# A change to a kernel

A Trainium2 kernel in raw Bass. Each change is traced through the code before it is run; then its result is given, and at the end why.

## The inputs

From the reference program:

~~~python
D_MODEL = 1024
BATCH = 1
SEQ = 256
DEPTH = 2
N_META = 16
A_HEADS = 8
A_HEAD_DIM = 64
KV_LATENT = 128
IDX_HEADS = 8
IDX_DIM = 64
TOPK_MAX = 256
Q_BLOCK = 128
R_HEADS = 4
R_QK_DIM = 64
R_V_DIM = 128
R_CHUNK = 128
ROPE_BASE = 10000.0
N_EXPERTS = 64
N_GROUPS = 8
TOP_GROUPS = 4
TOP_K = 8
D_EXPERT = 256
D_SHARED = 256
ROUTE_SCALE = 2.5
MOE_BLOCK = 128
DN_ALPHA = (2 * DEPTH) ** 0.25
DN_BETA = (8 * DEPTH) ** -0.25
EPS = 1e-6
IN_COLS = (A_HEADS * A_HEAD_DIM, KV_LATENT, IDX_HEADS * IDX_DIM, IDX_DIM, IDX_HEADS,
           R_HEADS * R_QK_DIM, R_HEADS * R_QK_DIM, R_HEADS * R_V_DIM, R_HEADS * R_V_DIM)
D_IN = sum(IN_COLS)
SPLIT_POINTS = tuple(int(v) for v in np.cumsum(IN_COLS)[:-1])
V_COL_START = SPLIT_POINTS[6]
V_COL_END = SPLIT_POINTS[7]
MIX_WIDTH = A_HEADS * A_HEAD_DIM + R_HEADS * R_V_DIM
kernel_name = "hymba_dsa_retnet_deepnorm_moe"
_drawn_inputs = setup_inputs
def setup_inputs(seed: int = 0) -> dict:
    key = jax.random.key(seed)
    ks = jax.random.split(key, 24)
    L = DEPTH
    def nrm(k, shape, scale):
        return jax.random.normal(k, shape, jnp.float32) * scale
    x = nrm(ks[0], (BATCH, SEQ, D_MODEL), 1.0)
    meta_tokens = nrm(ks[1], (N_META, D_MODEL), 1.0)
    w_in = nrm(ks[2], (L, D_MODEL, D_IN), D_MODEL ** -0.5)
    w_in = w_in.at[:, :, V_COL_START:V_COL_END].multiply(DN_BETA)
    w_uk = nrm(ks[3], (L, A_HEADS, A_HEAD_DIM, KV_LATENT), KV_LATENT ** -0.5)
    w_uv = nrm(ks[4], (L, A_HEADS, KV_LATENT, A_HEAD_DIM), KV_LATENT ** -0.5 * DN_BETA)
    kv_norm_w = 1.0 + nrm(ks[5], (L, KV_LATENT), 0.02)
    ret_norm_w = 1.0 + nrm(ks[6], (L, R_HEADS * R_V_DIM), 0.02)
    w_o = nrm(ks[7], (L, MIX_WIDTH, D_MODEL), MIX_WIDTH ** -0.5 * DN_BETA)
    ln1_g = 1.0 + nrm(ks[8], (L, D_MODEL), 0.02)
    ln1_b = nrm(ks[9], (L, D_MODEL), 0.02)
    w_router = nrm(ks[10], (L, D_MODEL, N_EXPERTS), D_MODEL ** -0.5)
    router_bias = nrm(ks[11], (L, N_EXPERTS), 0.01)
    w_gate = nrm(ks[12], (L, N_EXPERTS, D_MODEL, D_EXPERT), D_MODEL ** -0.5)
    w_up = nrm(ks[13], (L, N_EXPERTS, D_MODEL, D_EXPERT), D_MODEL ** -0.5)
    w_down = nrm(ks[14], (L, N_EXPERTS, D_EXPERT, D_MODEL), D_EXPERT ** -0.5 * DN_BETA)
    ws_gate = nrm(ks[15], (L, D_MODEL, D_SHARED), D_MODEL ** -0.5)
    ws_up = nrm(ks[16], (L, D_MODEL, D_SHARED), D_MODEL ** -0.5)
    ws_down = nrm(ks[17], (L, D_SHARED, D_MODEL), D_SHARED ** -0.5 * DN_BETA)
    ln2_g = 1.0 + nrm(ks[18], (L, D_MODEL), 0.02)
    ln2_b = nrm(ks[19], (L, D_MODEL), 0.02)
    return {"x": x, "meta_tokens": meta_tokens, "w_in": w_in, "w_uk": w_uk, "w_uv": w_uv,
            "kv_norm_w": kv_norm_w, "ret_norm_w": ret_norm_w, "w_o": w_o,
            "ln1_g": ln1_g, "ln1_b": ln1_b, "w_router": w_router, "router_bias": router_bias,
            "w_gate": w_gate, "w_up": w_up, "w_down": w_down,
            "ws_gate": ws_gate, "ws_up": ws_up, "ws_down": ws_down,
            "ln2_g": ln2_g, "ln2_b": ln2_b}
def setup_inputs(seed=0):
    import zlib
    import numpy as np
    out = dict(_drawn_inputs(seed))
    spreads = {}
    factors = {'kv_norm_w': 8.0, 'ret_norm_w': 3.068}
    for name, (base, spread) in spreads.items():
        noise = np.random.default_rng([zlib.crc32(name.encode()), seed]).standard_normal(out[name].shape)
        drawn = base * np.exp(spread * noise) if base else spread * noise
        out[name] = __import__('jax').numpy.asarray(drawn.astype(out[name].dtype))
    for name, factor in factors.items():
        out[name] = (out[name] * factor).astype(out[name].dtype)
    return out
~~~

## The kernel

This version passes the check below. Parts that the changes do not touch are left out, as marked.

~~~python
from contextlib import ExitStack
import numpy as np
import concourse.bass as bass
from concourse import mybir
F32 = mybir.dt.float32
I32 = mybir.dt.int32
ALU = mybir.AluOpType
ACT = mybir.ActivationFunctionType
AX = mybir.AxisListType.X
D = 1024
SEQ = 256
DEPTH = 2
META = 16
T = META + SEQ
A_HEADS, A_DIM, LAT = 8, 64, 128
I_HEADS = 8
N_SEL = min(256, SEQ // 4)
R_HEADS, R_QK, R_V = 4, 64, 128
# ... lines 19 to 23 left out
KC = D // 128
CHUNKS = [(0, 16), (16, 128), (144, 128)]
KEYS = [16, 144, 272]
# ... lines 27 to 29 left out
PAIRS = E // 2
# ... lines 31 to 46 left out
IN_COLS = [(1736, 2248), None, (640, 1152), (0, 512), (1224, 1736), (2248, 2760)]
# ... lines 48 to 50 left out
FIRST = [0, META]
def tally(rows):
    at, tables = 0, []
# ... lines 54 to 62 left out
PROJ_ORDER = [["v1", "v2", "v0", "ki", "ckv", "qi0", "qi1", "qi2", "qi3", "qa0", "qa1", "qa2", "qa3",
               "qk1", "qk2", "qk0"] + with_meta(l, ["g1", "g2"], "g0") for l in range(DEPTH)]
ON_DVE = ("ki", "qi1", "qi3")
PROJ = tally(PROJ_ORDER)
PROJ_ACT = tally([[n for n in row if n not in ON_DVE] for row in PROJ_ORDER])
# ... lines 68 to 76 stand in the diff
              (0, 0): {0: (6,), 1: (4, 5), 2: (2, 3)}, (1, 0): {1: (4, 5), 2: (2, 3)}}
TURNED = dict(zip(EVENTS, tally([[(n, half) for n in TURN_ORDER[e] for half in range(1 if n == 0 else 2)] for e in EVENTS])))
FEATURE_ACT = dict(zip(EVENTS, tally([[n for n in TURN_ORDER[e] if n for _ in range(1 if e == "start" else 4)]
# ... lines 80 to 91 left out
SUM_BANKS = [(4,), (0, 1), (2, 3)]
EXTRA_SUMS = [EXTRA * len(row) for row in SUM_ORDER]
SCORED = [3, 5]
SHARED = tally([[1, 2] + ([0] if l == 0 else []) for l in range(DEPTH)])
RET_ORDER = [[1, 2, 0], [1, 2]]
RET = tally(RET_ORDER)
# ... lines 98 to 104 stand in the diff
        [(2, h) for h in range(8)] + [(1, h) for h in range(8)]]
JOB_BASE = [0, 17]
# ... lines 107 to 112 stand in the diff
TENTH_AT = 384
def shape_constants():
    p = np.arange(128)
    c = {"ident": np.eye(128), "ones": np.ones((128, 128)), "alpha": ALPHA * np.eye(128)}
# ... lines 117 to 119 left out
    for n, (t0, w) in enumerate(CHUNKS):
# ... lines 121 to 136 left out
def decoder_kernel(nc, a, out):
    ctx = ExitStack()
    with ctx:
        def sb(name, shape, dt=F32):
            return ctx.enter_context(nc.sbuf_tensor(name, shape, dt))
        def sem(name):
            return ctx.enter_context(nc.semaphore(name))
        def per_layer(name):
            return [sem(f"{name}_{l}") for l in range(DEPTH)]
        bank = [ctx.enter_context(nc.psum_tensor(f"bank{i}", [128, 512], F32)) for i in range(8)]
# ... lines 147 to 153 left out
        ROWS_AT, FEATURES_AT, REGION_AT, REGION = 0, 3 * D, 3 * D + KC * T, 15232
        SMALL_AT = REGION_AT + REGION
# ... lines 156 to 158 left out
        region = arena[:, REGION_AT:SMALL_AT]
        ln_par = sb("ln_par", [128, 2, D])
        const = sb("const", [128, N_CONST])
        wuk, wuv, wr, retn_w = [arena[:, SMALL_AT + j * 512:SMALL_AT + (j + 1) * 512] for j in range(4)]
        wuk = wuk.rearrange("p (j c) -> p j c", j=4)
        wuv = wuv.rearrange("p (h d) -> p h d", h=8)
# ... lines 165 to 176 left out
        neg_max = sb("neg_max", [128, 17])
        row_sum = sb("row_sum", [128, 17])
        row_inv = sb("row_inv", [128, 17])
# ... lines 180 to 187 left out
        mx = carve([("qa", 4 * T), ("qi", 4 * T), ("kw", T), ("kd", T), ("ckvF", T), ("spare", 1360), ("ckv", 3 * 128),
                    ("ckvT", T), ("wi", 24), ("rot", 3 * 512), ("logit", 4 * T), ("v", 3 * 512), ("gate", 3 * 512),
                    ("rl", 2 * T), ("qk", 4 * T), ("lat", 8 * T), ("mask", 416), ("work", T)])
        qaT = mx["qa"].rearrange("p (b t) -> p b t", t=T)
        qiT = mx["qi"].rearrange("p (b t) -> p b t", t=T)
        kwT, kdT, ckvF = mx["kw"], mx["kd"], mx["ckvF"]
        ckv = mx["ckv"].rearrange("p (c f) -> p c f", c=3)
        ckvT = mx["ckvT"]
        wi = mx["wi"].rearrange("p (c h) -> p c h", c=3)
        rot = mx["rot"].rearrange("p (c f) -> p c f", c=3)
        rot_a, rot_b = mx["qk"][:, 0:512], mx["qk"][:, 512:1024]
        v_tok = mx["v"].rearrange("p (c f) -> p c f", c=3)
        gate = mx["gate"].rearrange("p (c f) -> p c f", c=3)
# ... lines 201 to 215 stand in the diff
                    ("gates", 192), ("logitT", T), ("score", 192),
                    ("biased", 192), ("best2", 192), ("grp", 24),
                    ("gt", 192), ("eq", 192), ("rank", 24), ("picked", 192), ("chosen", 192), ("tmp", 192),
                    ("gsum", 3), ("ginv", 3), ("cmax", 1), ("hid0", 256), ("quads", 256)])
        mo.update({name: region[:, at:at + n] for name, at, n in
# ... lines 221 to 251 left out
        k, at = {}, 0
# ... lines 253 to 269 left out
        small_mix = sem("small_mix")
# ... lines 271 to 273 left out
        ln_par_in = sem("ln_par_in")
        ln_cols_in = sem("ln_cols_in")
# ... lines 276 to 283 stand in the diff
        ckv_rstd_ready = sem("ckv_rstd_ready")
        ckv_ready = sem("ckv_ready")
# ... lines 286 to 289 left out
        q0_ready = sem("q0_ready")
        index_done = sem("index_done")
        index_relu = sem("index_relu")
# ... lines 293 to 310 left out
        logits_done = sem("logits_done")
        logits_masked = sem("logits_masked")
        max_ready = sem("max_ready")
        exp_done = sem("exp_done")
        inv_ready = sem("inv_ready")
        prob_ready = sem("prob_ready")
        prob_turned = sem("prob_turned")
# ... lines 318 to 326 stand in the diff
        ln_var_ready = sem("ln_var_ready")
# ... lines 328 to 396 left out
        def meta_quads(b, cols, rows=META):
# ... lines 398 to 400 left out
        def _(sp):
            def load_in(l, s, k0=0, k1=KC, arrived=None):
                src = w_in_v[l:l + 1, :, k0:k1, IN_COLS[s][0]:IN_COLS[s][1]].rearrange("l p k n -> (l p) k n")
                sp.dma_start(in_slot(s)[:, k0:k1, :], src).then_inc(arrived or w_in_in[s], 16)
            def load_key(l):
                for c0, c1, at in KEY_PARTS:
                    src = w_in_v[l:l + 1, :, :, c0:c1].rearrange("l p k n -> (l p) k n")
                    sp.dma_start(in_slot(KEY)[:, :, at:at + c1 - c0], src).then_inc(w_in_in[KEY], 16)
            def load_out(l, n):
                src = w_o_v[l:l + 1, :, 4 * n:4 * n + 4, :].rearrange("l p k n -> (l p) k n")
                sp.dma_start(ring[:, 1 + n, :].rearrange("p (k n) -> p k n", k=4), src).then_inc(w_in_in[1 + n], 16)
            def load_part(l, p, at, part, freed=None, user=None):
# ... lines 413 to 416 left out
                src = (gate_v, up_v, down_v)[part][bass.ds(l * PAIRS + p, 1)].rearrange("o p e n -> (o p) e n")
                if s == TENTH:
                    for e in range(2):
                        sp.dma_start(slot(s)[e], src[:, e, :]).then_inc(slot_in[s], 16)
                else:
                    sp.dma_start(slot(s), src).then_inc(slot_in[s], 16)
            def load_tenth_half(l, e):
                src = gate_v[bass.ds(l * PAIRS + 3, 1)].rearrange("o p e n -> (o p) e n")
                sp.dma_start(slot(TENTH)[e], src[:, e, :]).then_inc(slot_in[TENTH], 16)
# ... lines 426 to 449 left out
            for l in range(DEPTH):
                sp.wait_ge(proj_done, PROJ[l]["v0"])
                load_part(l, 0, 0, 0)
                sp.wait_ge(proj_done, PROJ[l]["ckv"])
# ... lines 454 to 456 left out
                sp.wait_ge(proj_done, PROJ[l]["qa3"])
                load_part(l, 1, 1, 0)
                sp.wait_ge(proj_done, PROJ[l]["qk0"])
# ... lines 460 to 466 stand in the diff
                    load_tenth_half(l, 0)
# ... lines 468 to 524 left out
            for n, half, ready, value in ((1, 0, out_ready, 1), (1, 1, out_by_pool, 1), (2, 0, out_ready, 2), (2, 1, out_ready, 3)):
                cols = slice(half * 512, (half + 1) * 512)
                sp.wait_ge(ready, value)
                sp.dma_start(out_v[:, n - 1, cols], h_tok[:, n, cols]).then_inc(out_stored, 16)
            sp.wait_ge(out_stored, 64)
        @block.tensor
        def _(pe):
            ident = k["ident"]
            mm = pe.matmul
# ... lines 534 to 650 left out
            def layer(l):
                before = "start" if l == 0 else (l - 1, 1)
                lo = FIRST[l]
                def evacuated(name):
                    if name in ON_DVE:
                        pe.wait_ge(proj_dve, PROJ_DVE[l][name])
                    else:
                        pe.wait_ge(proj_act, PROJ_ACT[l][name])
# ... lines 659 to 715 left out
                def index_scores(n, first, h0=0, h1=I_HEADS):
                    t0, w = CHUNKS[n]
                    for h in range(h0, h1):
# ... lines 719 to 726 left out
                        elif m == 4:
                            evacuated("qi2")
                        elif m == 6:
                            evacuated("qi3")
                        if m >= 4:
                            pe.wait_ge(index_relu, l * 16 + m - 3)
                        r = 64 * (h % 2)
                        keys = kdT if h % 2 else kwT
# ... lines 735 to 790 stand in the diff
                        n = (1, 2, 0)[j]
                        t0, w = CHUNKS[n]
                        if n == 0:
                            pe.wait_ge(olat_ready, LATENT_BASE[l] + len(LATENT[l]) - 1)
                        elif j == 0:
                            pe.wait_ge(logits_masked, jb + len(jobs))
                        hold_here(pe, rot_ready, l * 3 + j + 1)
                        for c in range(4):
# ... lines 799 to 818 stand in the diff
                            earlier = {"qk0": "qk1", "g1": "qk2", "g2": "qk0", "g0": "g1"}
# ... lines 820 to 825 stand in the diff
                    last = mm(bank[RET_BANK[0]][32 * h:32 * h + 32, 0:T - lo], qkT[r:r + 64, 2 + c, 0:32], qkT[r:r + 64, c, lo:T],
                              start=True, stop=True)
                last.then_inc(ret_scores, 1)
                pe.wait_ge(prob_copied, jb + len(jobs))
                for c in range(2):
                    for q0, k0, at, w in ((16, 16, 0, 256), (144, 144, 256, 128)):
                        for e in range(2):
                            r, b = 64 * e, SCORE_BANK[2 * c + e]
# ... lines 834 to 849 stand in the diff
                    if n == 0:
                        for h in range(R_HEADS):
                            rows = slice(32 * h, 32 * h + 32)
                            last = mm(b[rows, 0:128], decayed0[rows, 0:32], v_tok[rows, 0, h * 128:(h + 1) * 128], start=True, stop=True)
# ... lines 854 to 876 left out
                def project_out(n, half, kks):
                    t0, w = CHUNKS[n]
                    for kk in kks:
                        wo = ring[:, 1 + kk // 4, :].rearrange("p (k n) -> p k n", k=4)
                        if n == 0:
                            for q, o in enumerate(meta_quads(OUT_BANKS[0][0], 256)):
                                last = mm(o, mixT[kk][:, 0:w], wo[:, kk % 4, q * 256:(q + 1) * 256],
                                          start=(kk == 0), stop=(kk == KC - 1))
                        else:
# ... lines 886 to 892 stand in the diff
                project_out(1, 0, range(4))
# ... lines 894 to 1046 left out
        def _(act):
            def copy(o, i, s):
                act.activation(o, i, ACT.Copy).then_inc(s, 1)
            def rows_to_features(event, n):
# ... lines 1051 to 1057 left out
                for kk in range(4):
                    act.activation(hT[:, kk, t0:t0 + w], b[:, kk * w:(kk + 1) * w], ACT.Identity,
                                   scale=ln_gT[:, ph, l, kk:kk + 1], bias=ln_bT[:, ph, l, kk:kk + 1]).then_inc(hT_act, 1)
# ... lines 1061 to 1108 left out
            for l in range(DEPTH):
                lo = FIRST[l]
                jobs, jb = JOBS[l], JOB_BASE[l]
                def proj(name):
                    act.wait_ge(proj_done, PROJ[l][name])
                    b = bank[PROJ_BANK[name]]
                    dst = {"v": v_tok, "qk": rot, "g": gate}.get(name[:-1])
                    if dst is not None:
                        n = int(name[-1])
                        if n:
                            last = act.activation(dst[:, n, :], b[:, :], ACT.Copy)
                        elif name == "g0":
                            last = act.activation(gate[:, 0, 0:R_V], b[:, 0:R_V], ACT.Copy)
                        elif name == "v0":
                            act.wait_ge(v_zero, l + 1)
                            for q, o in enumerate(meta_quads(PROJ_BANK[name], 128, 32)):
                                last = act.activation(v_tok[32 * q:32 * q + 32, 0, q * 128:(q + 1) * 128], o, ACT.Copy)
                        else:
                            for q, o in enumerate(meta_quads(PROJ_BANK[name], 128)):
                                last = act.activation(dst[0:META, 0, q * 128:(q + 1) * 128], o, ACT.Copy)
                        last.then_inc(proj_act, 1)
                    elif name == "ckv":
                        copy(ckvF, b[:, 0:T], proj_act)
                    else:
                        copy((qiT if name[:2] == "qi" else qaT)[:, int(name[-1]), lo:T], b[:, 0:T - lo], proj_act)
# ... lines 1134 to 1138 left out
                for n, (t0, w) in enumerate(CHUNKS):
                    if n or l:
                        act.wait_ge(ckv_ssq, l * 3 + n)
                    act.activation(rl[0:w, 0, 0:128], bank[7][0:w, n * 128:(n + 1) * 128], ACT.Square,
                                   accum_out=ssq[0:w, n:n + 1]).then_inc(ckv_ssq, 1)
                proj("qi2")
                act.wait_ge(ckv_ssq, l * 3 + 3)
                def relu(n, first, h0=0, h1=I_HEADS):
                    for h in range(h0, h1):
                        m = first + h
                        act.wait_ge(index_done, l * 16 + m + 1)
                        if m >= 2:
                            act.wait_ge(index_added, l * 16 + m - 1)
# ... lines 1152 to 1198 stand in the diff
                    if j == 0:
                        act.wait_ge(rot_ready, l * 3 + 3)
                    copy(qkT[:, :, t0:t0 + w], bank[ROT_BANK[n]][:, 0:4 * w].rearrange("p (c t) -> p c t", c=4), rot_copied)
                def gate_sigmoid(n):
                    w, cols = (CHUNKS[n][1], 4 * R_V) if n else (128, R_V)
                    if RET[l][n] > 1:
                        act.wait_ge(gate_mul, RET[l][n] - 1)
                    act.wait_ge(proj_act, PROJ_ACT[l][f"g{n}"])
# ... lines 1207 to 1215 stand in the diff
                    t0, w = CHUNKS[n]
                    act.wait_ge(ret_turned, RET[l][n])
                    turned = bank[RET_BANK[n]][:, 0:512 if n else 128].rearrange("p (c t) -> p c t", c=4)
                    copy(qkT[:, :, t0:t0 + w], turned[:, :, 0:w], ret_mix)
# ... lines 1220 to 1233 left out
                act.activation(mo["xg"][:, 0:2 * XG].rearrange("p (a b) -> p a b", b=128), k["ident"].unsqueeze(1).to_broadcast([128, XG // 64, 128]),
                               ACT.Copy, scale=0.0).then_inc(rows_clear, 1)
                def shared_gate(n):
# ... lines 1237 to 1239 left out
                    if n:
# ... lines 1241 to 1243 left out
                        act.activation(gate_up[n], bank[7 - n][:, :], ACT.Copy).then_inc(shared_sig, 1)
# ... lines 1245 to 1267 left out
                else:
                    act.wait_ge(ln_shift_ready, NORM[(l, 1)][1])
                    act.activation(xhat[1][:, 1, 512:D], bank[SUM_BANKS[1][1]][:, :], ACT.Identity, scale=ln_rstd[:, 1:2],
                                   bias=ln_shift[:, 1:2]).then_inc(xhat_act, 1)
        @block.vector
        def _(dve):
            steps = [0]
            def step(ins):
                steps[0] += 1
                ins.then_inc(dve_step, 1)
            def after_steps():
                dve.wait_ge(dve_step, steps[0])
            def rows_to_features(event, n):
# ... lines 1281 to 1285 left out
                src = bank[banks[-1]][:, 0:count * w].rearrange("p (k t) -> p k t", k=count)
                dst = hT[:, ks, t0:t0 + w]
                if event == "start":
                    dve.tensor_copy(dst, src).then_inc(hT_dve, 1)
# ... lines 1290 to 1447 left out
            def round_(l, r, extra, shared_hidden=None):
                lo = FIRST[l]
# ... lines 1450 to 1482 left out
                def two_pairs(i, first=False, final=False):
                    for u in range(2):
# ... lines 1485 to 1503 left out
                        if rows_last:
                            turned(p + 1, 1 - u, i + 1, first=True)
                two_pairs(0, first=True)
                with dve.Fori(1, PAIRS // 2 - 1) as i:
                    two_pairs(i)
# ... lines 1509 to 1514 stand in the diff
            for l in range(DEPTH):
                lo = FIRST[l]
                jobs, jb = JOBS[l], JOB_BASE[l]
# ... lines 1518 to 1523 left out
                def proj(name):
                    dve.wait_ge(proj_done, PROJ[l][name])
                    dve.tensor_copy(qiT[:, int(name[-1]), lo:T], bank[PROJ_BANK[name]][:, 0:T - lo]).then_inc(proj_dve, 1)
# ... lines 1527 to 1529 left out
                dve.wait_ge(small_mix, l * 64 + 64)
# ... lines 1531 to 1535 left out
                dve.tensor_copy(ckvT, bank[5][:, 0:T]).then_inc(ckvT_ready, 1)
                proj("qi3")
                def choose(n, first):
                    K = KEYS[n]
                    wk = work[:, 0:K]
                    for h in range(I_HEADS):
                        m = first + h
                        dve.wait_ge(index_relu, l * 16 + m + 1)
# ... lines 1544 to 1546 left out
                    dve.wait_ge(index_added, l * 16 + first + 8)
                    for _ in range(N_SEL // 8):
# ... lines 1549 to 1551 left out
                        after_steps()
                    step(dve.tensor_scalar(masks[n], wk, -2e38, NEG, ALU.is_gt, ALU.mult))
                    after_steps()
                    step(dve.tensor_tensor(masks[n], masks[n], causal[n], ALU.min))
                    after_steps()
                dve.wait_ge(const_in, 16)
# ... lines 1558 to 1591 stand in the diff
                    .then_inc(ret_decayed, 1)
# ... lines 1593 to 1711 left out
        def _(pool):
            steps = [0]
            def step(ins):
                steps[0] += 1
                ins.then_inc(pool_step, 1)
            def after_steps():
                pool.wait_ge(pool_step, steps[0])
            step(pool.memset(half_pow[:, :], -0.5))
            after_steps()
            def load_mix(l):
                pool.dma_start(wuk[:, :, :], a["w_uk"][l:l + 1].rearrange("l (j e) d c -> (l e d) j c", e=2)).then_inc(small_mix, 16)
                pool.dma_start(wuv[:, :, :], a["w_uv"][l:l + 1].rearrange("l h c d -> (l c) h d")).then_inc(small_mix, 16)
                pool.dma_start(kvn_w[:, :], a["kv_norm_w"][l:l + 1, :].partition_broadcast(128)).then_inc(small_mix, 16)
# ... lines 1725 to 1884 left out
~~~

## The check

Each version is built for the chip and then run in the instruction-level simulator with its race detector on. The run must end, and the outputs must be finite and agree with the reference within bounds. A version can fail by a data race, a semaphore race, a deadlock, NaN or inf, wrong values, a read of memory that it has not written, or a refusal by the build. The simulator fills memory that was never written with NaN and refuses most reads of bytes that still belong to an earlier tile.

## Change 1, to the kernel above

~~~diff
--- before.py
+++ after.py
@@ -68,9 +68,10 @@
 PROJ_DVE = tally([[n for n in row if n in ON_DVE] for row in PROJ_ORDER])
 PROJ_BANK = {"v1": 6, "v2": 5, "v0": 2, "ki": 3, "ckv": 4, "qi0": 0, "qi1": 1, "qi2": 2, "qi3": 3, "qa0": 0, "qa1": 1,
              "qa2": 2, "qa3": 3, "qk1": 0, "qk2": 1, "qk0": 0, "g1": 1, "g2": 0, "g0": 1}
-FILL = [{2: ("qk2", 0, 4), 4: ("qk2", 4, 8), 6: ("qk0", 0, 8), 8: ("g1", 0, 4), 10: ("g1", 4, 8), 12: ("g2", 0, 4),
-         14: ("g2", 4, 8)} for l in range(DEPTH)]
-FILL[0][16] = ("g0", 0, 8)
+FILL = [[[("qk2", 0, 3)], [("qk2", 3, 6)], [("qk2", 6, 8), ("qk0", 0, 4)], [("qk0", 4, 8), ("g1", 0, 2)], [("g1", 2, 5)],
+         [("g1", 5, 8)], [("g2", 0, 3)], [("g2", 3, 6)], [("g2", 6, 8)], [("g0", 0, 8)]],
+        [[("qk2", 0, 3)], [("qk2", 3, 6)], [("qk2", 6, 8), ("qk0", 0, 4)], [("qk0", 4, 8), ("g1", 0, 2)], [("g1", 2, 5)],
+         [("g1", 5, 8)], [("g2", 0, 3)], [("g2", 3, 6)], [("g2", 6, 8)]]]
 EVENTS = ["start", (0, 0), (0, 1), (1, 0)]
 TURN_ORDER = {"start": [1, 2, 0], (0, 0): [0, 1, 2], (0, 1): [1, 2, 0], (1, 0): [1, 2]}
 TURN_BANKS = {"start": {1: (5, 7), 2: (0, 1), 0: (7,)}, (0, 1): {1: (5, 7), 2: (0, 1), 0: (7,)},
@@ -98,7 +99,6 @@
 RET_ALL = [RET[l][RET_ORDER[l][-1]] for l in range(DEPTH)]
 RET_BANK = {1: 4, 2: 5, 0: 6}
 SCORE_BANK = [4, 5, 2, 3]
-OUT_A_BANK = [0, 1, 7, 0]
 ROT_BANK = {1: 2, 2: 3, 0: 6}
 DEC = 256 + 128
 JOBS = [with_meta(0, [], (0, None)) + [(2, h) for h in range(8)] + [(1, h) for h in range(8)],
@@ -107,6 +107,13 @@
 LATENT = [[(0, [0])] + [(g + 1, list(range(1 + 4 * g, 5 + 4 * g))) for g in range(4)],
           [(g + 1, list(range(4 * g, 4 * g + 4))) for g in range(4)]]
 LATENT_BASE = [0, 5]
+STEPS = [[[0]] + [[m, m + 1] for m in range(1, 17, 2)], [[m, m + 1] for m in range(0, 16, 2)]]
+def group_of(l, m):
+    return next((at, group, members) for at, (group, members) in enumerate(LATENT[l]) if m in members)
+def slot_of(l, m):
+    return (m - 1 if l == 0 else m) % 8
+KV = ["k0", "k1", "k2", "k3", "v1", "v2", "v0"]
+KV_BANK = {"k0": 4, "k1": 5, "k2": 6, "k3": 7, "v1": 1, "v2": 2, "v0": 3}
 CONSTS = [("ident", 128), ("ones", 128), ("alpha", 128), ("cos", 96), ("sin", 96), ("decay", 4 * DEC), ("decay0", T),
           ("causal", 144 + 272), ("causal0", 16), ("iota_t", T), ("tri", 64), ("quarter", 1), ("gate_at", PAIRS)]
 N_CONST = sum(n for _, n in CONSTS)
@@ -201,15 +208,21 @@
         rl = mx["rl"].rearrange("p (b t) -> p b t", t=T)
         sg_tmp = mx["rl"][:, 0:512]
         qkT = mx["qk"].rearrange("p (b t) -> p b t", t=T)
-        latT = mx["lat"].rearrange("p (h t) -> p h t", t=T)
+        keyT = mx["lat"][:, 0:4 * T].rearrange("p (j t) -> p j t", t=T)
+        val = mx["lat"][:, 4 * T:4 * T + 1024].rearrange("p (c n) -> p c n", c=2)
+        val0 = region[:, 4480:4608].rearrange("p (g d) -> p g d", g=2)
         masks = {1: mx["mask"][:, 0:144], 2: mx["mask"][:, 144:416]}
         work = mx["work"]
         mixT = [qaT[:, b, :] for b in range(4)] + [qkT[:, b, :] for b in range(4)]
-        pT = region[:, 1088:4160].rearrange("p (g j q) -> p g j q", g=2, j=3)
+        pT = region[:, 1088:3136].rearrange("p (g j q) -> p g j q", g=2, j=2)
+        pT0 = region[:, 3136:3392].rearrange("p (g q) -> p g q", g=2)
         ret_stats = region[:, 4160:4232].rearrange("p (c f) -> p c f", c=12)
         decayed = region[:, 2624:4160].rearrange("p (h n) -> p h n", h=4)
         decayed0 = region[:, 1088:1088 + T]
-        logit = mx["logit"].rearrange("p (b t) -> p b t", t=T)
+        logits_of = [mx["logit"].rearrange("p (b t) -> p b t", t=T), region[:, 3392:3392 + 4 * T].rearrange("p (b t) -> p b t", t=T)]
+        def logit(l, m):
+            s = slot_of(l, m)
+            return logits_of[s // 4][:, s % 4, :]
         o_ret = rot
         xhat = [region[:, at:at + 3072].rearrange("p (b n) -> p b n", b=3) for at in (9143, 9192)]
         mo = carve([("xg", XG_ROOM), ("xgT", 2 * 1024), ("slot7", 2048), ("selg", 2 * T), ("left", T),
@@ -276,8 +289,10 @@
         proj_done = sem("proj_done")
         proj_act = sem("proj_act")
         proj_dve = sem("proj_dve")
-        lat_done = sem("lat_done")
-        lat_ready = sem("lat_ready")
+        wuk_turned = sem("wuk_turned")
+        wuk_ready = sem("wuk_ready")
+        kv_done = sem("kv_done")
+        kv_ready = sem("kv_ready")
         ckv_turned = sem("ckv_turned")
         ckv_ssq = sem("ckv_ssq")
         ckv_var_ready = sem("ckv_var_ready")
@@ -318,9 +333,7 @@
         prob_copied = sem("prob_copied")
         olat_done = sem("olat_done")
         olat_ready = sem("olat_ready")
-        out_a_done = sem("out_a_done")
         w_o_half_used = sem("w_o_half_used")
-        out_a_ready = sem("out_a_ready")
         mix_done = sem("mix_done")
         sums_done = sem("sums_done")
         extra_done = per_layer("extra_done")
@@ -460,7 +473,7 @@
                 load_part(l, 1, 1, 1)
                 sp.wait_ge(proj_done, PROJ[l][PROJ_ORDER[l][-1]])
                 load_part(l, 1, 1, 2)
-                sp.wait_ge(out_a_done, l * 4 + 4)
+                sp.wait_ge(olat_done, LATENT_BASE[l] + len(LATENT[l]))
                 sp.dma_start(wsd, wsd_v[l:l + 1].rearrange("l p j n -> (l p) j n")).then_inc(ws_down_in, 16)
                 if l == 1:
                     sp.wait_ge(ret_decayed, l * 5 + 5)
@@ -735,56 +748,90 @@
                         mm(bank[4 + m % 4][:, 0:KEYS[n]], qiT[r:r + 64, h // 2, t0:t0 + w], keys[r:r + 64, 0:KEYS[n]],
                            start=True, stop=True).then_inc(index_done, 1)
                 index_scores(2, 0)
+                pe.wait_ge(small_mix, l * 64 + 64)
+                for j in range(4):
+                    last = pe.transpose(bank[1][:, j * 128:(j + 1) * 128], wuk[:, j, :], ident)
+                last.then_inc(wuk_turned, 1)
                 pe.wait_ge(w_in_in[QA], l * 16 + 16)
                 project_features("qa0", QA, 0, 128, lo)
+                pe.wait_ge(wuk_ready, l + 1)
                 project_features("qa1", QA, 128, 128, lo)
                 project_features("qa2", QA, 256, 128, lo)
                 index_scores(1, 8, 0, 4)
                 project_features("qa3", QA, 384, 128, lo)
                 index_scores(1, 8, 4)
-                pe.wait_ge(small_mix, l * 64 + 64)
-                for h in range(A_HEADS):
-                    if h < 4:
-                        pe.wait_ge(index_relu, l * 16 + 13 + h)
-                    else:
-                        pe.wait_ge(lat_ready, l * 8 + h - 3)
-                    if h % 2 == 0:
-                        evacuated(f"qa{h // 2}")
-                    r = 64 * (h % 2)
-                    mm(bank[4 + h % 4][:, 0:T - lo], wuk[r:r + 64, h // 2, :], qaT[r:r + 64, h // 2, lo:T],
-                       start=True, stop=True).then_inc(lat_done, 1)
+                for j in range(4):
+                    pe.wait_ge(index_relu, l * 16 + 13 + j)
+                    mm(bank[KV_BANK[f"k{j}"]][:, 0:T], wuk[:, j, :], ckvT, start=True, stop=True).then_inc(kv_done, 1)
+                evacuated("qa3")
+                for n in (1, 2):
+                    t0, w = CHUNKS[n]
+                    mm(bank[KV_BANK[f"v{n}"]][:, :], ckvT[:, t0:t0 + w], wuv.rearrange("p h d -> p (h d)"), start=True, stop=True)\
+                        .then_inc(kv_done, 1)
+                for i in range(4):
+                    last = mm(bank[KV_BANK["v0"]][32 * i:32 * i + 32, 0:128], ckvT[:, 0:32], wuv[:, i::4, :], start=True, stop=True)
+                last.then_inc(kv_done, 1)
                 pe.wait_ge(w_in_in[QK], l * 16 + 16)
                 project_tokens("qk1")
                 jobs, jb = JOBS[l], JOB_BASE[l]
-                def logits(m):
-                    n, h = jobs[m]
-                    if m >= 2:
-                        pe.wait_ge(logits_masked, jb + m - 1)
-                    elif m == 0:
-                        pe.wait_ge(lat_ready, l * 8 + 8)
-                    t0, w = CHUNKS[n]
+                def logits(ms):
+                    n = jobs[ms[0]][0]
+                    if ms[0] >= 2:
+                        pe.wait_ge(logits_masked, jb + ms[-1] - 1)
+                    elif ms[0] == 1:
+                        pe.wait_ge(logits_masked, jb + 1)
+                    else:
+                        pe.wait_ge(kv_ready, l * len(KV) + len(KV))
                     if n == 0:
                         pe.wait_ge(q0_ready, 1)
-                    q = work[:, 0:128] if n == 0 else latT[:, h, t0:t0 + w]
-                    mm(bank[2 + m % 2][:, 0:KEYS[n]], q, ckvT[:, 0:KEYS[n]], start=True, stop=True).then_inc(logits_done, 1)
+                        for j in range(4):
+                            last = mm(bank[2][32 * j:32 * j + 32, 0:16], work[:, 32 * j:32 * j + 32], keyT[:, j, 0:16], start=True, stop=True)
+                        last.then_inc(logits_done, 1)
+                        return
+                    t0, w = CHUNKS[n]
+                    for m in ms:
+                        h = jobs[m][1]
+                        r = 64 * (h % 2)
+                        mm(bank[2 + m % 2][:, 0:KEYS[n]], qaT[r:r + 64, h // 2, t0:t0 + w], keyT[r:r + 64, h // 2, 0:KEYS[n]],
+                           start=True, stop=True).then_inc(logits_done, 1)
                 def turn_probs(m):
                     n, _ = jobs[m]
+                    at, group, members = group_of(l, m)
                     pe.wait_ge(prob_ready, jb + m + 1)
                     if m >= 2:
                         pe.wait_ge(prob_copied, jb + m - 1)
-                    for j in range(n + 1):
+                    b = bank[4 + m % 2]
+                    for j in range(1, n + 1):
                         t0, w = CHUNKS[j]
-                        last = pe.transpose(bank[4 + m % 2][0:w, j * 128:(j + 1) * 128], logit[:, m % 4, t0:t0 + w], ident)
+                        last = pe.transpose(b[:, (j - 1) * 128:j * 128], logit(l, m)[:, t0:t0 + w], ident)
+                    if m == members[-1]:
+                        for i in range(4):
+                            src = logit(l, m) if n == 0 else logits_of[slot_of(l, m) // 4][:, i, :]
+                            last = mm(b[32 * i:32 * i + 32, 256:384], src[:, 0:32], ident, start=True, stop=True)
                     last.then_inc(prob_turned, 1)
-                def out_latent(at, group, members):
-                    n, cols = jobs[members[0]][0], 128 * len(members)
+                def out_heads(at, group, members):
+                    n, g = jobs[members[0]][0], group % 2
                     pe.wait_ge(prob_copied, jb + members[-1] + 1)
                     if at >= 2:
                         pe.wait_ge(olat_ready, LATENT_BASE[l] + at - 1)
-                    for j in range(n + 1):
-                        w = CHUNKS[j][1]
-                        last = mm(bank[7 - group % 2][:, 0:cols], ckv[0:w, j, :], pT[0:w, group % 2, j, 0:cols],
-                                  start=(j == 0), stop=(j == n))
+                    o = bank[7 - g]
+                    if n == 0:
+                        for h in range(A_HEADS):
+                            i, r = 32 * (h % 4), 64 * (h % 2)
+                            last = mm(o[r:r + 64, (h // 2) * 16:(h // 2 + 1) * 16], val0[i:i + 16, h // 4, :],
+                                      pT0[i:i + 16, g, 16 * h:16 * h + 16], start=True, stop=True)
+                        last.then_inc(olat_done, 1)
+                        return
+                    for a in range(2):
+                        for e in range(2):
+                            i, r, h = 32 * (2 * a + e), 64 * e, jobs[members[2 * a + e]][1]
+                            mm(o[r:r + 64, a * 128:(a + 1) * 128], val0[i:i + 16, h // 4, :], pT0[i:i + 16, g, :],
+                               start=True, stop=False)
+                        for j in range(n):
+                            for e in range(2):
+                                r, h, c = 64 * e, jobs[members[2 * a + e]][1], 128 * (2 * a + e)
+                                last = mm(o[r:r + 64, a * 128:(a + 1) * 128], val[:, j, 64 * h:64 * h + 64], pT[:, g, j, c:c + 128],
+                                          start=False, stop=(j == n - 1))
                     last.then_inc(olat_done, 1)
                 def turn_rotated(js):
                     for j in js:
@@ -799,20 +846,11 @@
                             last = pe.transpose(bank[ROT_BANK[n]][:, c * w:(c + 1) * w], rot[0:w, n, c * 128:(c + 1) * 128],
                                                 ident[0:w, 0:w])
                         last.then_inc(rot_turned, 1)
-                for m in range(len(jobs) + 4):
-                    if m < len(jobs):
-                        logits(m)
-                    if m == len(jobs) + 2:
-                        turn_rotated((0, 1))
-                    if 0 <= m - 3 < len(jobs):
-                        turn_probs(m - 3)
-                    if m == len(jobs) + 3:
-                        turn_rotated((2,))
-                    for at, (group, members) in enumerate(LATENT[l]):
-                        if members[-1] == m - 4:
-                            out_latent(at, group, members)
-                    if m in FILL[l]:
-                        name, k0, k1 = FILL[l][m]
+                steps = STEPS[l]
+                for s in range(len(steps) + 1):
+                    if s < len(steps):
+                        logits(steps[s])
+                    for name, k0, k1 in FILL[l][s]:
                         if k0 == 0:
                             if name == "g1":
                                 pe.wait_ge(w_in_in[G], l * 16 + 16)
@@ -820,6 +858,16 @@
                             if name in earlier:
                                 evacuated(earlier[name])
                         project_tokens(name, k0, k1)
+                    for at, (group, members) in enumerate(LATENT[l]):
+                        if s >= 2 and members[-1] == steps[s - 2][-1]:
+                            out_heads(at, group, members)
+                    if s == len(steps):
+                        turn_rotated((0, 1))
+                    if s:
+                        for m in steps[s - 1]:
+                            turn_probs(m)
+                turn_rotated((2,))
+                out_heads(len(LATENT[l]) - 1, *LATENT[l][-1])
                 pe.wait_ge(rot_copied, l * 3 + 3)
                 for h in range(R_HEADS):
                     r, c = 64 * (h % 2), h // 2
@@ -834,16 +882,6 @@
                             last = mm(bank[b][:, at:at + w], qkT[r:r + 64, 2 + c, k0:k0 + 128], qkT[r:r + 64, c, q0:T],
                                       start=True, stop=True)
                     last.then_inc(ret_scores, 1)
-                evacuated(PROJ_ORDER[l][-1])
-                evacuated("g2")
-                pe.wait_ge(olat_ready, LATENT_BASE[l] + len(LATENT[l]))
-                for h in range(A_HEADS):
-                    r = 64 * (h % 2)
-                    if h == 6:
-                        pe.wait_ge(out_a_ready, l * 4 + 1)
-                    last = mm(bank[OUT_A_BANK[h // 2]][r:r + 64, 0:T - lo], wuv[:, h, :], latT[:, h, lo:T], start=True, stop=True)
-                    if h % 2:
-                        last.then_inc(out_a_done, 1)
                 def ret_values(n):
                     t0, w = CHUNKS[n]
                     b = bank[RET_BANK[n]]
@@ -886,7 +924,9 @@
                             last = mm(bank[OUT_BANKS[n][half]][0:w, :], mixT[kk][:, t0:t0 + w],
                                       wo[:, kk % 4, half * 512:(half + 1) * 512], start=(kk == 0), stop=(kk == KC - 1))
                     return last
-                pe.wait_ge(out_a_ready, l * 4 + 4)
+                evacuated(PROJ_ORDER[l][-1])
+                evacuated("g2")
+                pe.wait_ge(olat_ready, LATENT_BASE[l] + len(LATENT[l]))
                 pe.wait_ge(w_in_in[KEY], l * 48 + 48)
                 if l == 0:
                     project_out(0, 0, range(4))
@@ -1152,47 +1192,55 @@
                         act.activation(rl[:, m % 2, 0:KEYS[n]], bank[4 + m % 4][:, 0:KEYS[n]], ACT.Relu)\
                             .then_inc(index_relu, 1)
                 relu(2, 0)
+                act.wait_ge(wuk_turned, l + 1)
+                copy(wuk.rearrange("p j c -> p (j c)"), bank[1][:, :], wuk_ready)
                 for b in range(3):
                     proj(f"qa{b}")
                 relu(1, 8, 0, 4)
                 proj("qa3")
                 relu(1, 8, 4)
-                for h in range(A_HEADS):
-                    act.wait_ge(lat_done, l * 8 + h + 1)
-                    copy(latT[:, h, lo:T], bank[4 + h % 4][:, 0:T - lo], lat_ready)
+                for at, name in enumerate(KV):
+                    act.wait_ge(kv_done, l * len(KV) + at + 1)
+                    b = bank[KV_BANK[name]]
+                    if name[0] == "k":
+                        copy(keyT[:, at, :], b[:, 0:T], kv_ready)
+                    elif name == "v0":
+                        copy(val0[:, :, :], b[:, 0:128].rearrange("p (g d) -> p g d", g=2), kv_ready)
+                    else:
+                        copy(val[:, int(name[1]) - 1, :], b[:, :], kv_ready)
                 proj("qk1")
                 def probs(m):
                     n, h = jobs[m]
-                    at = next(j for j, (_, members) in enumerate(LATENT[l]) if m in members)
-                    group, members = LATENT[l][at]
+                    at, group, members = group_of(l, m)
                     act.wait_ge(prob_turned, jb + m + 1)
                     if at >= 2 and m == members[0]:
                         act.wait_ge(olat_done, LATENT_BASE[l] + at - 1)
                     b, c = bank[4 + m % 2], 128 * members.index(m)
-                    first = act.activation(pT[0:16, group % 2, 0, c:c + 128], b[0:16, 0:128], ACT.Copy)
-                    if n == 0:
-                        first.then_inc(prob_copied, 1)
-                    else:
-                        act.activation(pT[:, group % 2, 1:n + 1, c:c + 128],
-                                       b[:, 128:(n + 1) * 128].rearrange("p (j q) -> p j q", j=n),
-                                       ACT.Copy).then_inc(prob_copied, 1)
+                    if n:
+                        last = act.activation(pT[:, group % 2, 0:n, c:c + 128], b[:, 0:n * 128].rearrange("p (j q) -> p j q", j=n), ACT.Copy)
+                    if m == members[-1]:
+                        last = act.activation(pT0[:, group % 2, :], b[:, 256:384], ACT.Copy)
+                    last.then_inc(prob_copied, 1)
                 def job_probs(m):
-                    return logit[:, m % 4, 0:KEYS[jobs[m][0]]]
-                filled = {m + 1: name for m, (name, _, k1) in FILL[l].items() if k1 == KC}
-                for m in range(len(jobs) + 3):
-                    if m < len(jobs):
-                        x = job_probs(m)
-                        act.wait_ge(max_ready, jb + m + 1)
-                        act.activation(x, x, ACT.Exp, bias=neg_max[:, m:m + 1], scale=A_DIM ** -0.5,
-                                       accum_out=row_sum[:, m:m + 1]).then_inc(exp_done, 1)
-                    if 1 <= m <= len(jobs):
-                        x = job_probs(m - 1)
-                        act.wait_ge(inv_ready, jb + m)
-                        act.activation(x, x, ACT.Copy, scale=row_inv[:, m - 1:m]).then_inc(prob_ready, 1)
-                    if m in filled:
-                        proj(filled[m])
-                    if 2 <= m < len(jobs) + 2:
-                        probs(m - 2)
+                    return logit(l, m)[:, 0:KEYS[jobs[m][0]]]
+                steps = STEPS[l]
+                for s in range(len(steps) + 1):
+                    if s < len(steps):
+                        for m in steps[s]:
+                            x = job_probs(m)
+                            act.wait_ge(max_ready, jb + m + 1)
+                            act.activation(x, x, ACT.Exp, bias=neg_max[:, m:m + 1], scale=A_DIM ** -0.5,
+                                           accum_out=row_sum[:, m:m + 1]).then_inc(exp_done, 1)
+                        for m in steps[s]:
+                            x = job_probs(m)
+                            act.wait_ge(inv_ready, jb + m + 1)
+                            act.activation(x, x, ACT.Copy, scale=row_inv[:, m:m + 1]).then_inc(prob_ready, 1)
+                    for name, _, k1 in FILL[l][s]:
+                        if k1 == KC:
+                            proj(name)
+                    if s:
+                        for m in steps[s - 1]:
+                            probs(m)
                 for j, n in enumerate((1, 2, 0)):
                     t0, w = CHUNKS[n]
                     act.wait_ge(rot_turned, l * 3 + j + 1)
@@ -1207,9 +1255,6 @@
                     act.activation(sg_tmp[0:w, 0:cols], gate[0:w, n, 0:cols], ACT.Sigmoid).then_inc(gate_sig, 1)
                 act.wait_ge(index_added, l * 16 + 16)
                 gate_sigmoid(RET_ORDER[l][0])
-                for b in range(4):
-                    act.wait_ge(out_a_done, l * 4 + b + 1)
-                    copy(mixT[b][:, lo:T], bank[OUT_A_BANK[b]][:, 0:T - lo], out_a_ready)
                 for n in RET_ORDER[l][1:]:
                     gate_sigmoid(n)
                 for n in RET_ORDER[l]:
@@ -1509,6 +1554,7 @@
                 two_pairs(PAIRS // 2 - 1, final=True)
             step(dve.memset(ssq[:], 1.0))
             step(dve.memset(ret_mv[:], 1.0))
+            step(dve.memset(logit(0, 0)[:, 0:32], 0.0))
             after_steps()
             for n in (1, 2, 0):
                 rows_to_features("start", n)
@@ -1558,34 +1604,40 @@
                 choose(2, 0)
                 choose(1, 8)
                 if l == 0:
-                    dve.wait_ge(lat_ready, 8)
-                    dve.tensor_copy(work[:, 0:128].rearrange("p (h q) -> p h q", h=8), latT[:, :, 0:16]).then_inc(q0_ready, 1)
-                for m in range(len(jobs) + 4):
-                    if m < len(jobs):
+                    q0 = work[:, 0:128].rearrange("p (j q) -> p j q", j=4)
+                    dve.wait_ge(proj_act, PROJ_ACT[0]["qa3"])
+                    step(dve.memset(work[:, 0:128], 0.0))
+                    after_steps()
+                    step(dve.tensor_copy(q0[0:64, :, 0:16], qaT[0:64, :, 0:16]))
+                    after_steps()
+                    dve.tensor_copy(q0[64:128, :, 16:32], qaT[64:128, :, 0:16]).then_inc(q0_ready, 1)
+                steps_of = STEPS[l]
+                for s in range(len(steps_of) + 2):
+                    for m in steps_of[s] if s < len(steps_of) else []:
                         n = jobs[m][0]
                         dve.wait_ge(logits_done, jb + m + 1)
-                        if m >= 4:
-                            dve.wait_ge(prob_turned, jb + m - 3)
+                        if m >= 8:
+                            dve.wait_ge(prob_turned, jb + (m - 8 if l == 0 else m - 8) // 4 * 4 + 4 + (1 if l == 0 and m > 8 else 0))
                         K = KEYS[n]
-                        dve.tensor_tensor_reduce(logit[:, m % 4, 0:K], bank[2 + m % 2][:, 0:K],
+                        dve.tensor_tensor_reduce(logit(l, m)[:, 0:K], bank[2 + m % 2][:, 0:K],
                                                  k["causal0"] if n == 0 else masks[n], 1.0, -3e38, ALU.add, ALU.max,
                                                  row_max[:, m:m + 1]).then_inc(logits_masked, 1)
                         dve.wait_ge(logits_masked, jb + m + 1)
                         dve.tensor_scalar(neg_max[:, m:m + 1], row_max[:, m:m + 1], -(A_DIM ** -0.5), None, ALU.mult)\
                             .then_inc(max_ready, 1)
-                    if 1 <= m <= len(jobs):
-                        dve.wait_ge(exp_done, jb + m)
-                        dve.reciprocal(row_inv[:, m - 1:m], row_sum[:, m - 1:m]).then_inc(inv_ready, 1)
+                    for m in steps_of[s] if s < len(steps_of) else []:
+                        dve.wait_ge(exp_done, jb + m + 1)
+                        dve.reciprocal(row_inv[:, m:m + 1], row_sum[:, m:m + 1]).then_inc(inv_ready, 1)
                     for at, (group, members) in enumerate(LATENT[l]):
-                        if members[-1] == m - 4:
+                        if s >= 2 and members[-1] == steps_of[s - 2][-1]:
                             n = jobs[members[0]][0]
                             dve.wait_ge(olat_done, LATENT_BASE[l] + at + 1)
                             src = bank[7 - group % 2]
                             if n == 0:
-                                o, i_ = latT[:, :, 0:16], src[:, 0:128].rearrange("p (h q) -> p h q", h=8)
+                                o, i_ = qaT[:, :, 0:16], src[:, 0:64].rearrange("p (j q) -> p j q", j=4)
                             else:
-                                t0, h0 = CHUNKS[n][0], jobs[members[0]][1]
-                                o, i_ = latT[:, h0:h0 + 4, t0:t0 + 128], src[:, :].rearrange("p (h q) -> p h q", h=4)
+                                t0, j0 = CHUNKS[n][0], jobs[members[0]][1] // 2
+                                o, i_ = qaT[:, j0:j0 + 2, t0:t0 + 128], src[:, 0:256].rearrange("p (j q) -> p j q", j=2)
                             dve.tensor_copy(o, i_).then_inc(olat_ready, 1)
                 dve.wait_ge(ret_scores, l * 3 + 1)
                 dve.tensor_tensor(decayed0[:, 0:T - lo], bank[RET_BANK[0]][:, 0:T - lo], k["decay0"][:, lo:T], ALU.mult)\
~~~

### Trace

1. The diff, hunk by hunk.
- `FILL` becomes a list per step; `OUT_A_BANK` goes.
- New `STEPS`, `group_of`, `slot_of`, `KV`, `KV_BANK` (banks 4, 5, 6, 7, 1, 2, 3).
- `latT` gives way to `keyT`, `val`, `val0`; `pT` shrinks, `pT0` is new; logits get 8 slots.
- New semaphores `wuk_turned`, `wuk_ready`, `kv_done`, `kv_ready`; `lat_*` and `out_a_*` go.
- SP: the `wsd` load waits on `olat_done`.
- PE: `wuk` transposed into bank 1; key and value matmuls; paired `logits`; `turn_probs`; `out_heads` into banks 7 and 6; new step loop; old output matmuls removed.
- ACT: `wuk` copy, `KV` copies, `probs`, step loop.
- DVE: a memset, the `q0` build, step loop, copies into `qaT`.

2. Layout. `mx["lat"]` holds 8·272 = 2176 floats; `keyT` takes 1088 and `val` ends at 2112. In `region`: `pT` 1088..3136, `pT0` ..3392, `logits_of[1]` ..4480, `val0` ..4608. By the `carve` sizes, if packed in order, `qi` is 1088..2176, `kw` ..2448, `kd` ..2720, `ckvF` ..2992, `spare` ..4352, `ckv` ..4736. So `val0` and the tail of `logits_of[1]` overlay `ckv`. The printed PE reader of `ckv` is removed, and ACT writes `val0` after `kv_done`, which follows matmuls on `ckvT`; the lines that turn `ckv` into `ckvT` are left out.

3. Bank 1 for the `wuk` transpose. Is `qi1` out of bank 1? `qi1` is in `ON_DVE`. `index_scores(2, 0)` runs `evacuated("qi3")` at m = 6, a wait on `proj_dve` at the count of `qi3`, which comes after `qi1` in the tally. The bank is free. `qa1` reuses it after `pe.wait_ge(wuk_ready, l + 1)`. ACT overwrites `wuk` after `wuk_turned`, raised on the last transpose; the Trainium skill, "TensorE: Matmul & The Clock Gate", states that matmuls end in program order, so one increment covers the four.

4. Key and value matmuls. `wuk[:, j, :]` is now [latent, (e d)], so the output is [128, 272] per head pair, matching `keyT[r:r + 64, h // 2]`. Bank 4+j is last read by relu m = 12+j, and the wait is `index_relu` ≥ 13+j. Banks 1, 2, 3 held `qa1`..`qa3`, released by `evacuated("qa3")`. `wuv[:, i::4, :]` puts heads i and i+4 in quadrant i, which fits `val0[i:i + 16, h // 4]` with i = 32·(h % 4). The PE wait for `ckvT_ready` is not printed.

5. Logits. `logits([0])` waits `kv_ready` ≥ 7l+7, freeing banks 2 and 3. Layer 0: step [1, 2] waits `logits_masked` ≥ 1 (job 0, bank 2); [3, 4] waits ≥ 3; [15, 16] waits ≥ 15. Layer 1: [2, 3] waits ≥ 17+2. Each pair uses row tiles 0 and 64 but banks 2 and 3, so no bank is shared. For job 0 all four matmuls use row tile 0, with different column quadrants. The `q0` build gives row 16h+t for head h.

6. Logit slots. Job 0 takes slot 7 and jobs 1..8 slots 0..7. The DVE waits: m = 8 needs `prob_turned` ≥ 4; m = 9..11 need 5; m = 12..15 need 9; m = 16 needs 13. m = 12 writes slot 3, last read at `turn_probs(4)`, so 9 over-waits. Does it deadlock? m = 12 is in step 6; `turn_probs(8)` sits at PE s = 5 and needs only earlier DVE work. m = 16 (step 8) needs `turn_probs(12)` at PE s = 7. m = 8 (step 4) needs `turn_probs(3)` at s = 3. Layer 1: m = 8 needs 17+4, m = 12 needs 17+8, both exact. No cycle forms.

7. First read of job 0's slot. `turn_probs(0)` reads `logit(0, 0)[:, 0:32]`; the reduce writes only 0:16. The memset at kernel start supplies 16:32, at `region` 4208..4240, inside `spare`. `ret_stats` (4160..4232) is written later. Other users of those bytes between the memset and job 0 are in lines left out.

8. `turn_probs` in banks 4 and 5. Transposes fill columns 0..256 and the four matmuls fill 256..384 by quadrant, all with operands at partition 0. `prob_copied` ≥ jb+m−1 releases the bank. `pT` and `pT0` of group g are rewritten after `olat_done` ≥ base+at−1. Groups run 0, 1, 2, 3, 4, so parity alternates as the waits assume.

9. `out_heads`, n = 0 (layer 0, PE s = 2). g = 0, so `o = bank[7]`. The loop gives:
- h = 0: i = 0, r = 0, out partitions 0..63, columns 0..16, operands at partition 0.
- h = 1: i = 32, r = 64, partitions 64..127, columns 0..16.
- h = 2: i = 64, r = 0, partitions 0..63, columns 16..32, operands at partition 64.
- h = 3: i = 96, r = 64, partitions 64..127, columns 16..32.
- h = 4: i = 0, r = 0, columns 32..48.
K is 16, and `val0[i:i + 16]` and `pT0[i:i + 16]` start at 0, 32, 64, 96, so these are four different row tiles. h = 0 and h = 2 write bank 7, quadrants 0 and 1, from row tiles 0 and 64; h = 1 and h = 3 do the same on quadrants 2 and 3 from row tiles 32 and 96. Is there a wait between them? The loop holds none; the only increment is `last.then_inc(olat_done, 1)` after h = 7.

10. Does program order make that safe? The TensorE page cited in step 3 also says that matmuls on different row groups run concurrently, starting about 4 ns apart. The Trainium skill, "PSUM — Partial Sum Buffer", states that different row tiles may not access one bank at the same time, that software must order them, and that two such writes of one tiling mode into one bank and quadrant raise the collision error at 4 or more fp32 columns. Here each write has 16 columns. By contrast the printed retention score loop picks `SCORE_BANK[2 * c + e]`, a separate bank per row tile. The pairs (0, 2), (1, 3), (2, 4) and onward are unordered writes to bank 7 from different row tiles: a PSUM bank conflict.

11. `out_heads`, n > 0. For a = 0 the two start matmuls use row tiles 0 and 32 into one bank on different quadrants, followed with no wait by K = 128 matmuls on the same quadrants; a = 1 uses row tiles 64 and 96. This is the same kind of exposure, met later. On written-bits: each `start=True` clears the bank's bits only on the quadrants it writes, e = 0 and e = 1 write different quadrants, and those of a = 1 come only after group a = 0 has issued its last matmul, so the sums hold.

12. Removed waits. `evacuated(PROJ_ORDER[l][-1])`, `evacuated("g2")` and the `olat_ready` wait move ahead of `project_out`, where `mixT` (`qaT`) is read. DVE overwrites `qaT` heads after `olat_done`, behind the logits that read them; `olat_done` reaches 5 and 9, which SP awaits. `turn_rotated` waits `olat_ready` ≥ base+len−1 before bank 6 in layer 1, where the last group (4) also uses bank 7, and group 3 used bank 6. `FILL` has 10 and 9 entries for s = 0..9 and 0..8.

13. Weighing. Counts, shapes and slots close in steps 3 to 8 and 12, apart from unprinted lines. The first fault the printed lines show is in steps 9 and 10: back-to-back matmuls from row tiles 0 and 64 (and 32 and 96) into the same quadrants of bank 7, present on every schedule, first at layer 0, s = 2. The forecast is a failure by PSUM bank conflict there, ahead of the like case in step 11.

Verdict before the run: it fails with a data race (chance of passing: 22 in 100).

### Result

The version failed with a data race.

~~~text
PsumBankConflict: PSUM bank conflict (core 0): PE WRITE(bank7) and the earlier PE WRITE(bank7) both use PSUM bank 7, partitions 0-31, and nothing orders them: the earlier instruction is PE instruction #240 and engine PE is only synchronized with PE instructions through #219. PSUM collision: two Tensor Engine matmuls from different row tiles (stationary operands at SBUF partitions 0 and 64, tiling mode 32x64) write the same PSUM bank quadrant (partitions 0-63 and 0-63) without ordering. The PE array runs different row tiles of one tiling mode concurrently; on trn2 this is NRT error 1004 (PSUM_COLLISION) at 4 or more fp32 columns per matmul and silently wrong sums at 1-2 columns.
Prior Instruction I-958 :  PE Matmult wait:S[prob_copied]>=1 out=[dt.float32@bank7_set:[[512, 64], [1, 16]]] in=[dt.float32@arena_set+8384:[[22528, 16], [1, 16]], dt.float32@arena_set+9728:[[22528, 16], [1, 64]]] start_tensor_calc=True stop_tensor_calc=True tile_size=(32, 64) tile_position=(0, 0) 
Current Instruction I-960 :  PE Matmult out=[dt.float32@bank7_set+16:[[512, 64], [1, 16]]] in=[dt.float32@arena_set+1450208:[[22528, 16], [1, 16]], dt.float32@arena_set+1451520:[[22528, 16], [1, 64]]] start_tensor_calc=True stop_tensor_calc=True tile_size=(32, 64) tile_position=(64, 0) 
~~~

## Why change 1 failed

Another version passed the same check. Against the failing version:

~~~diff
--- before.py
+++ after.py
@@ -210,16 +210,16 @@
         qkT = mx["qk"].rearrange("p (b t) -> p b t", t=T)
         keyT = mx["lat"][:, 0:4 * T].rearrange("p (j t) -> p j t", t=T)
         val = mx["lat"][:, 4 * T:4 * T + 1024].rearrange("p (c n) -> p c n", c=2)
-        val0 = region[:, 4480:4608].rearrange("p (g d) -> p g d", g=2)
+        val0 = mx["gate"][0:64, 256:512].rearrange("p (j d) -> p j d", j=4)
         masks = {1: mx["mask"][:, 0:144], 2: mx["mask"][:, 144:416]}
         work = mx["work"]
         mixT = [qaT[:, b, :] for b in range(4)] + [qkT[:, b, :] for b in range(4)]
         pT = region[:, 1088:3136].rearrange("p (g j q) -> p g j q", g=2, j=2)
-        pT0 = region[:, 3136:3392].rearrange("p (g q) -> p g q", g=2)
+        pT0 = region[0:64, 3136:3648].rearrange("p (g q) -> p g q", g=2)
         ret_stats = region[:, 4160:4232].rearrange("p (c f) -> p c f", c=12)
         decayed = region[:, 2624:4160].rearrange("p (h n) -> p h n", h=4)
         decayed0 = region[:, 1088:1088 + T]
-        logits_of = [mx["logit"].rearrange("p (b t) -> p b t", t=T), region[:, 3392:3392 + 4 * T].rearrange("p (b t) -> p b t", t=T)]
+        logits_of = [mx["logit"].rearrange("p (b t) -> p b t", t=T), region[:, 3648:3648 + 4 * T].rearrange("p (b t) -> p b t", t=T)]
         def logit(l, m):
             s = slot_of(l, m)
             return logits_of[s // 4][:, s % 4, :]
@@ -768,8 +768,8 @@
                     t0, w = CHUNKS[n]
                     mm(bank[KV_BANK[f"v{n}"]][:, :], ckvT[:, t0:t0 + w], wuv.rearrange("p h d -> p (h d)"), start=True, stop=True)\
                         .then_inc(kv_done, 1)
-                for i in range(4):
-                    last = mm(bank[KV_BANK["v0"]][32 * i:32 * i + 32, 0:128], ckvT[:, 0:32], wuv[:, i::4, :], start=True, stop=True)
+                for e in range(2):
+                    last = mm(bank[KV_BANK["v0"]][32 * e:32 * e + 32, 0:256], ckvT[:, 0:32], wuv[:, e::2, :], start=True, stop=True)
                 last.then_inc(kv_done, 1)
                 pe.wait_ge(w_in_in[QK], l * 16 + 16)
                 project_tokens("qk1")
@@ -805,9 +805,10 @@
                         t0, w = CHUNKS[j]
                         last = pe.transpose(b[:, (j - 1) * 128:j * 128], logit(l, m)[:, t0:t0 + w], ident)
                     if m == members[-1]:
-                        for i in range(4):
-                            src = logit(l, m) if n == 0 else logits_of[slot_of(l, m) // 4][:, i, :]
-                            last = mm(b[32 * i:32 * i + 32, 256:384], src[:, 0:32], ident, start=True, stop=True)
+                        for i in range(4 if n else 2):
+                            src = logits_of[slot_of(l, m) // 4][:, i, :] if n else logit(l, m)
+                            r, c = 32 * (i % 2), 256 + 128 * (i // 2)
+                            last = mm(b[r:r + 32, c:c + 128], src[:, 0:32], ident, start=True, stop=True)
                     last.then_inc(prob_turned, 1)
                 def out_heads(at, group, members):
                     n, g = jobs[members[0]][0], group % 2
@@ -817,15 +818,15 @@
                     o = bank[7 - g]
                     if n == 0:
                         for h in range(A_HEADS):
-                            i, r = 32 * (h % 4), 64 * (h % 2)
-                            last = mm(o[r:r + 64, (h // 2) * 16:(h // 2 + 1) * 16], val0[i:i + 16, h // 4, :],
-                                      pT0[i:i + 16, g, 16 * h:16 * h + 16], start=True, stop=True)
+                            i, r, j = 32 * (h % 2), 64 * (h % 2), h // 2
+                            last = mm(o[r:r + 64, 16 * j:16 * j + 16], val0[i:i + 16, j, :], pT0[i:i + 16, g, 16 * h:16 * h + 16],
+                                      start=True, stop=True)
                         last.then_inc(olat_done, 1)
                         return
                     for a in range(2):
                         for e in range(2):
-                            i, r, h = 32 * (2 * a + e), 64 * e, jobs[members[2 * a + e]][1]
-                            mm(o[r:r + 64, a * 128:(a + 1) * 128], val0[i:i + 16, h // 4, :], pT0[i:i + 16, g, :],
+                            i, r, h = 32 * e, 64 * e, jobs[members[2 * a + e]][1]
+                            mm(o[r:r + 64, a * 128:(a + 1) * 128], val0[i:i + 16, h // 2, :], pT0[i:i + 16, g, a * 128:(a + 1) * 128],
                                start=True, stop=False)
                         for j in range(n):
                             for e in range(2):
@@ -1205,7 +1206,7 @@
                     if name[0] == "k":
                         copy(keyT[:, at, :], b[:, 0:T], kv_ready)
                     elif name == "v0":
-                        copy(val0[:, :, :], b[:, 0:128].rearrange("p (g d) -> p g d", g=2), kv_ready)
+                        copy(val0[:, :, :], b[0:64, 0:256].rearrange("p (j d) -> p j d", j=4), kv_ready)
                     else:
                         copy(val[:, int(name[1]) - 1, :], b[:, :], kv_ready)
                 proj("qk1")
@@ -1219,7 +1220,8 @@
                     if n:
                         last = act.activation(pT[:, group % 2, 0:n, c:c + 128], b[:, 0:n * 128].rearrange("p (j q) -> p j q", j=n), ACT.Copy)
                     if m == members[-1]:
-                        last = act.activation(pT0[:, group % 2, :], b[:, 256:384], ACT.Copy)
+                        cols = 256 if n else 128
+                        last = act.activation(pT0[:, group % 2, 0:cols], b[0:64, 256:256 + cols], ACT.Copy)
                     last.then_inc(prob_copied, 1)
                 def job_probs(m):
                     return logit(l, m)[:, 0:KEYS[jobs[m][0]]]
~~~

The fault is in `out_heads`, branch `n == 0`: `i, r = 32 * (h % 4), 64 * (h % 2)`. Head 0 takes `val0` and `pT0` from partition 0, head 2 from partition 64, and both write bank 7, partitions 0..63, 16 columns each. These match I-958 (`tile_position=(0, 0)`, `bank7_set`) and I-960 (`tile_position=(64, 0)`, `bank7_set+16`). The loop holds no wait, and `olat_done` rises only after head 7.

The rule comes from the Trainium skill, "PSUM — Partial Sum Buffer": row tiles of one tiling mode that write one bank quadrant unordered collide, with error 1004 from 4 fp32 columns up. The message says the same, so at 16 columns a chip would be harmed too (not run).

The kernel before the change had no such pair: `out_latent` took `ckv[0:w, j, :]` from partition 0 each time.

The repair sets `i, r, j = 32 * (h % 2), 64 * (h % 2), h // 2`, so row tile 0 writes only partitions 0..63 and row tile 32 only 64..127; `val0` and `pT0` are relaid on 64 partitions, and `n > 0` gets `i = 32 * e`. That cures the measured same-quadrant case. Row tiles 0 and 32 still share a bank on different quadrants, which the vendor's wording, per bank, may not allow; the simulator pass does not settle it.

The trace in hindsight. Steps 9 and 10 decided it, naming heads 0 and 2 in bank 7. Steps 2, 4 and 7 rested on left-out lines; the failing run had already passed layer 0's key and value matmuls and `turn_probs(0)` without a complaint when it stopped (I-958 waits on `prob_copied`), but it says nothing of layer 1. The passing version keeps step 4's key matmuls and the left-out lines before them, but it moves `val0` and the second logits buffer, so it does not settle steps 2 and 7 as the failing version laid them out. Step 11's second exposure is half kept in the passing version: row tiles 64 and 96 for `a = 1` are gone, but the K = 128 matmuls still follow the `val0` matmuls on the same quadrants with no wait. The check accepts that, likely because the message's rule covers one tiling mode only; on a chip it is not run.

To carry over. When a change packs small-K matmuls into one PSUM bank, tabulate each one's operand start partition against its output quadrants. Two matmuls of one tiling mode with different start partitions and a shared bank quadrant need a wait or an explicit drain between them, another bank, or a layout that ties each quadrant to one row tile.
